# A change to a kernel

A Trainium2 kernel in Tile. Each change is traced through the code before it is run; then its result is given, and at the end why.

## The inputs

From the reference program:

~~~python
D_MODEL = 1024
BATCH = 1
SEQ = 256
DEPTH = 2
N_MIXERS = 2
N_A_LAYERS = (DEPTH + N_MIXERS - 1) // N_MIXERS
N_B_LAYERS = DEPTH // N_MIXERS
D_FF = 4 * D_MODEL
RMS_EPS = 1e-6
ROPE_THETA = 10000.0
N_MOD = 6
D_RNN = 1280
LRU_BLOCKS = 5
LRU_BLOCK = D_RNN // LRU_BLOCKS
CONV_WIDTH = 4
LRU_C = 8.0
N_HEADS = 16
HEAD_DIM = D_MODEL // N_HEADS
KV_DIM = HEAD_DIM
IDX_HEADS = 8
IDX_DIM = 64
TOPK_MAX = 256
Q_BLOCK = 128
B_WIDTHS = (N_HEADS * HEAD_DIM, KV_DIM, KV_DIM, IDX_HEADS * IDX_DIM, IDX_DIM, IDX_HEADS)
B_IN = sum(B_WIDTHS)
B_SPLITS = tuple(int(v) for v in np.cumsum(B_WIDTHS)[:-1])
GRID_W = 64
NA_HEADS = 8
NA_HEAD_DIM = 64
NA_WIN_ROWS = 8
NA_WIN_COLS = 16
NA_WIDTH = NA_HEADS * NA_HEAD_DIM
MLA_HEADS = 8
MLA_Q_RANK = 384
MLA_KV_RANK = 256
MLA_NOPE_DIM = 64
MLA_ROPE_DIM = 32
MLA_V_DIM = 64
MLA_WIDTH = MLA_HEADS * MLA_V_DIM
ROPE_BASE = 10000.0
N_EXPERTS = 16
EC_CAPACITY = 2
EXPERT_FF = 1024
PLE_DIM = 256
IN_COLS = sum(IN_SPLITS)
def setup_inputs(seed=0):
    out = dict(first_inputs(seed))
    for name, value in second_inputs(seed + 1).items():
        if name != "x":
            out[name + "_2"] = value
    return out
def setup_inputs(seed=0):
    import zlib
    import numpy as np
    out = dict(_drawn_inputs(seed))
    spreads = {}
    factors = {'norm_mix_g': 2.783,
     'norm_ffn_g': 2.921,
     'a_conv_b': 3.345,
     'a_gate_r_b': 8.0,
     'a_gate_i_b': 7.833,
     'b_q_norm_g': 8.0,
     'b_k_norm_g': 8.0,
     'norm_mix_2': 7.951,
     'na_rpb_2': 8.0,
     'mla_q_norm_2': 8.0,
     'mla_kv_norm_2': 8.0,
     'norm_moe_2': 7.766,
     'norm_ple_2': 8.0,
     'norm_final_2': 5.653}
    for name, (base, spread) in spreads.items():
        noise = np.random.default_rng([zlib.crc32(name.encode()), seed]).standard_normal(out[name].shape)
        drawn = base * np.exp(spread * noise) if base else spread * noise
        out[name] = __import__('jax').numpy.asarray(drawn.astype(out[name].dtype))
    for name, factor in factors.items():
        out[name] = (out[name] * factor).astype(out[name].dtype)
    return out
~~~

## The kernel

This version passes the check below. Parts that the changes do not touch are left out, as marked.

~~~python
from contextlib import ExitStack
import numpy as np
import concourse.bass as bass
import concourse.tile as tile
from concourse import mybir
from concourse._compat import with_exitstack
F32 = mybir.dt.float32
F32R = mybir.dt.float32r
AF = mybir.ActivationFunctionType
ALU = mybir.AluOpType
AX = mybir.AxisListType
PSUM = bass.MemoryType.PSUM
D = 1024
T = 256
# ... lines 15 to 66 left out
def _layout(inp):
# ... lines 68 to 109 left out
    ci = np.clip(c2[None] - cq[:, None] + 15, 0, 30)
    rl = np.arange(2)
    e = np.arange(6)
    ri = (e[None] - 2) - rl[:, None] + 7
    z = a["na_rpb_2"][:, :, ri][..., ci]
    z = np.where(inside, z, np.float32(NEG))
# ... lines 116 to 120 left out
    o["norm_final"] = np.broadcast_to(a["norm_final_2"][None], (128, D))
    return {k: np.ascontiguousarray(v) for k, v in o.items()}
# ... lines 123 to 162 left out
def body(ctx: ExitStack, tc, A, out, dbg=None):
    nc = tc.nc
    ve, sc, gp, pe = nc.vector, nc.scalar, nc.gpsimd, nc.tensor
    ctx.enter_context(tc.manual_schedule())
    fix = ctx.enter_context(tc.tile_pool(name="fix", bufs=1))
# ... lines 168 to 172 left out
    act = [fix.tile([128, 8, T], F32R, name=f"act{i}") for i in range(2)]
    act2 = [fix.tile([128, 8, T], F32R, name=f"act2{i}") for i in range(2)]
# ... lines 175 to 177 left out
    modc = fix.tile([128, 2, 48], F32, name="modc")
    condR = fix.tile([128, NK, 32], F32, name="condR")
    sml = fix.tile([128, 512], F32, name="sml")
    selT = fix.tile([128, T], F32, name="selT")
    ones_row = fix.tile([16, T], F32, name="ones_row")
    gp.memset(ones_row, 1.0)
# ... lines 184 to 198 left out
    def mark(nm):
        MARKS.append((nm, counted["n"]))
    def tmp():
        return tmpp.tile([128, 512], F32, name="tmp")
# ... lines 203 to 205 left out
    def psA():
        return psp.tile([128, 512], F32, name="psA")
    def psW():
        return psp.tile([128, 512], F32, name="psW")
# ... lines 210 to 212 left out
    def VC(name, i=0, n=None):
        o, w = COLS[name]
        return col[:, o + i:o + (w if n is None else i + n)]
    ident = C("ident")
    plan = []
    def load(key, *parts):
        plan.append((key, parts))
    def load_cols(key, src, c0, n):
# ... lines 221 to 229 stand in the diff
    def load_ffn(l):
        for j in range(16):
# ... lines 232 to 244 stand in the diff
    load_cols(("bin", 0), A["b_w_in"], 0, 200)
    for i in range(3):
        load_k512(("bin", 1 + i), A["b_w_in"], 200 + 512 * i)
    load_ada(1, 1)
    for i in range(4):
        load_rows(("bout", i), A["b_w_out"], 2 * i, 2)
    load_ada(1, 2)
    load_ffn(1)
    for l in range(2):
        w = A["w_in_2"][l]
        for i in range(4):
            load_cols(("naqk", l, i), w, 256 * i, 256)
        load_k512(("nav", l), w, 1024)
        for i, n in enumerate((256, 256, 160)):
            load_cols(("lat", l, i), w, 1536 + 256 * i, n)
        for i, n in enumerate((512, 256)):
            load(("wq", l, i), (V3(3, n), A["mla_wq_up_2"][l][:, 512 * i:512 * i + n].rearrange("(k p) n -> p k n", p=128)))
        load_rows(("wkv", l), A["mla_wkv_up_2"][l], 0, 2)
        for i in range(8):
            load_cols(("gate", l, i), w, 2208 + 256 * i, 256)
        for nm in ("na", "mla"):
            for i in range(2):
                load((nm + "o", l, i), (V3(4, 512), A[f"w_{nm}_o_2"][l][:, 512 * i:512 * i + 512]
                                        .rearrange("(k p) n -> p k n", p=128)))
        for i in range(4):
            load_rows(("wout", l, i), A["w_out_2"][l], 2 * i, 2)
        for e in range(16):
            if e == 12:
                load_rows(("plew", l), A["ple_w_2"][l], 0, 2)
            for nm in ("1", "3", "2"):
                for i in range(4):
                    load_rows(("moe" + nm, l, e, i), A[f"moe_w{nm}_2"][l, e], 2 * i, 2)
        for i in range(4):
            load_rows(("pleg", l, i), A["ple_gate_w_2"][l], 2 * i, 2)
    sc.dma_start(out=col, in_=A["cols"])
    sc.dma_start(out=con, in_=A["consts"])
    gp.dma_start(out=xt, in_=A["x"].rearrange("(t p) d -> p t d", p=128))
# ... lines 282 to 289 left out
    def pieces_cols(key):
        for f in range(2):
            piece_cols(key, f, 256, f == 1)
    def pieces_rows(key):
        for i in range(2):
            piece_row(key, i, i == 1)
# ... lines 296 to 298 left out
                piece(key + (i,), lambda s, j=j: V3(4, 512)(s)[:, 2 * j:2 * j + 2, :], j == 1)
    def pieces_ffn(l):
        for n in range(34):
            if n < 32:
                piece_cols(("f1", l, n // 2), n % 2, 256, n % 2 == 1)
            if n >= 2:
                piece_row(("f2", l, (n - 2) // 2), n % 2, n % 2 == 1)
# ... lines 306 to 320 stand in the diff
    for i in range(4):
        piece(("bin", 0), lambda s, i=i: V3(NK, 200)(s)[:, 2 * i:2 * i + 2, :], i == 3)
    for i in range(3):
        pieces_k512(("bin", 1 + i))
    barriers.add(len(pieces))
    for i in range(4):
        pieces_rows(("bout", i))
    barriers.add(len(pieces))
    pieces_ffn(1)
    for l in range(2):
        for i in range(4):
            pieces_cols(("naqk", l, i))
        pieces_k512(("nav", l))
        for i in range(2):
            pieces_cols(("lat", l, i))
        piece_cols(("lat", l, 2), 0, 160, False)
        piece_cols(("lat", l, 2), 1, 160, True, 32)
        for i, nf in enumerate((2, 1)):
# ... lines 339 to 342 left out
        for i in range(8):
            pieces_cols(("gate", l, i))
        for nm in ("nao", "mlao"):
            for i in range(2):
                for f in range(2):
                    piece((nm, l, i), lambda s, f=f: V3(4, 512)(s)[:, :, f * 256:f * 256 + 256], f == 1)
        for i in range(4):
            pieces_rows(("wout", l, i))
        barriers.add(len(pieces))
        for i in range(4):
            pieces_rows(("pleg", l, i))
        barriers.add(len(pieces))
    ready = {}
    pos = {"split": 0, "use": 0}
    def split_next():
# ... lines 358 to 365 left out
        sc.activation(out=h, in_=src, func=AF.Copy)
        ve.tensor_tensor(out=lw, in0=src, in1=h.bitcast(F32), op=ALU.subtract)
# ... lines 368 to 371 left out
    def use_piece(key):
        i = pos["use"]
        assert pieces[i][0] == key, (pieces[i][0], key)
        while pos["split"] <= i:
            split_next()
        while pos["split"] < len(pieces) and pos["split"] <= i + LOOK and pieces[pos["split"]][0] in st.where:
            if any(i < b <= pos["split"] for b in barriers):
                break
            split_next()
        pos["use"] += 1
        return ready.pop(i)
    def look_ahead():
        i = pos["use"]
        while pos["split"] < len(pieces) and pos["split"] < i + LOOK + 1 and pieces[pos["split"]][0] in st.where:
            split_next()
    def mm3(ps, s_hi, s_lo, m_hi, m_lo, first, last):
        pe.matmul(ps, s_hi, m_hi, start=first, stop=False)
        pe.matmul(ps, s_lo, m_hi, start=False, stop=False)
        pe.matmul(ps, s_hi, m_lo, start=False, stop=last)
    def ws(ps, key, rhs, c0=0, pc=None):
        wh, wl = pc if pc is not None else use_piece(key)
        k = wh.shape[1]
        for i in range(k):
            sl = slice(c0, c0 + 128)
            mm3(ps, wh[:, i, sl], wl[:, i, sl], rhs[0][:, i, :], rhs[1][:, i, :], i == 0, i == k - 1)
    def wm(banks, key, lhs, k0, ktot, kl=None):
        wh, wl = use_piece(key)
        kk, ncol = wh.shape[1], wh.shape[2]
        kl = k0 if kl is None else kl
        for i in range(kk):
            k = k0 + i
            for tt in range(NT):
                xh = lhs[0][:, kl + i, tt * 128:tt * 128 + 128]
                xl = lhs[1][:, kl + i, tt * 128:tt * 128 + 128]
                for n, b in enumerate(banks[tt]):
                    w = min(512, ncol - 512 * n)
                    mm3(b[:, 0:w], xh, xl, wh[:, i, 512 * n:512 * n + w], wl[:, i, 512 * n:512 * n + w],
                        k == 0, k == ktot - 1)
    def rstd_of(ss, n, width):
        v = small(width)
        ve.tensor_scalar(out=v, in0=ss, scalar1=1.0 / n, scalar2=EPS, op0=ALU.mult, op1=ALU.add)
        r = small(width)
        gp.tensor_tensor(out=r, in0=v, in1=mhalf[:, 0:width], op=ALU.pow)
        return r
    def newton_rsqrt(y, v, t):
        ve.tensor_scalar(out=y.bitcast(mybir.dt.int32), in0=v.bitcast(mybir.dt.int32), scalar1=-0.5,
                         scalar2=1597463007.0, op0=ALU.mult, op1=ALU.add)
# ... lines 419 to 424 left out
    def norm_x():
        ss = small(4)
        for tt in range(NT):
            if tt == 0:
                sc.activation(out=xn[:, tt], in_=xt[:, tt], func=AF.Square, accum_out=ss[:, tt:tt + 1])
# ... lines 430 to 437 left out
    def split_to(hi, lo, ps, a=None, b=None):
        n = ps.shape[-1]
        t = tmp()[:, 0:n]
        if a is None:
            sc.activation(out=hi, in_=ps, func=AF.Copy)
            ve.tensor_tensor(out=lo, in0=ps, in1=hi.bitcast(F32), op=ALU.subtract)
            return
        if b is None:
            sc.activation(out=hi, in_=ps, func=AF.Copy, scale=a)
            ve.scalar_tensor_tensor(out=lo, in0=ps, scalar=a, in1=hi.bitcast(F32), op0=ALU.mult, op1=ALU.subtract)
            return
        sc.activation(out=hi, in_=ps, func=AF.Identity, scale=a, bias=b)
        ve.tensor_scalar(out=t, in0=ps, scalar1=a, scalar2=b, op0=ALU.mult, op1=ALU.add)
        gp.tensor_tensor(out=lo, in0=t, in1=hi.bitcast(F32), op=ALU.subtract)
    def transpose_x(dst, a, b):
        for c2 in range(4):
            ps = psW()
# ... lines 455 to 458 left out
            for c in (2 * c2, 2 * c2 + 1):
                o = (c % 2) * 256
                split_to(dst[0][:, c, :], dst[1][:, c, :], ps[:, o:o + 256], a[:, c:c + 1],
                         None if b is None else b[:, c:c + 1])
    def transpose_to(dst, c0, src, nch):
        for c2 in range(nch // 2):
            ps = psW()
# ... lines 466 to 469 left out
            k = c0 + 2 * c2
            split_to(dst[0][:, k:k + 2, :].rearrange("p k t -> p (k t)"),
                     dst[1][:, k:k + 2, :].rearrange("p k t -> p (k t)"), ps)
    def dump(i):
        if dbg is not None:
            gp.dma_start(out=dbg[i].rearrange("(t p) d -> p t d", p=128), in_=xt)
    cond = VC("cond")
    sig = small(8)
    sc.activation(out=sig, in_=cond, func=AF.Sigmoid)
    ve.tensor_tensor(out=cond, in0=cond, in1=sig, op=ALU.mult)
    ve.tensor_copy(condR, cond.unsqueeze(2).broadcast_to([128, NK, 32]))
    mhalf = sml[:, 0:4]
    gp.memset(mhalf, -0.5)
    gp.memset(sml[:, 4:5], 1.0)
    def ada_mm(l, g):
        ps = psW()
        for k in range(NK):
            w = st.get(("ada", l, g, k))
            for q in range(4):
                pe.matmul(ps[32 * q:32 * q + 32, :], condR[:, k, :], w[:, 512 * q:512 * q + 512],
                          start=k == 0, stop=k == NK - 1, tile_position=(0, 32 * q))
            st.done(("ada", l, g, k))
        t = tmp()
        sc.activation(out=t, in_=ps, func=AF.Copy)
# ... lines 494 to 503 stand in the diff
        a = sml[:, 416 + 8 * (v // 2):424 + 8 * (v // 2)]
        ve.scalar_tensor_tensor(out=a, in0=modv(l, v), scalar=1.0, in1=g, op0=ALU.add, op1=ALU.mult)
        return a
    grow = [misc[:, 3072 + 1024 * i:4096 + 1024 * i] for i in range(2)]
    def g_rows(l, v, dst):
        for n in range(2):
            ps = psW()
            for c in range(4):
                k = 8 * v + 4 * n + c
                pe.matmul(ps[:, c * 128:c * 128 + 128], modc[:, l, k:k + 1].broadcast_to([128, 128]), ident,
                          start=True, stop=True)
            sc.activation(out=dst[:, 512 * n:512 * n + 512], in_=ps, func=AF.Copy)
    def add_out(banks, g):
        for tt in range(NT):
            for n in range(2):
                sl = slice(512 * n, 512 * n + 512)
                if g is None:
                    ve.tensor_tensor(out=xt[:, tt, sl], in0=banks[tt][n], in1=xt[:, tt, sl], op=ALU.add)
                elif isinstance(g, float):
                    ve.scalar_tensor_tensor(out=xt[:, tt, sl], in0=banks[tt][n], scalar=g, in1=xt[:, tt, sl],
                                            op0=ALU.mult, op1=ALU.add)
                else:
                    t = tmp()
                    ve.tensor_tensor(out=t, in0=banks[tt][n], in1=g[:, sl], op=ALU.mult)
                    ve.tensor_tensor(out=xt[:, tt, sl], in0=t, in1=xt[:, tt, sl], op=ALU.add)
    def ffn(l, hold=0):
        banks = [[psA(), psA()], [psA(), psA()]]
        hid = {}
        for n in range(34):
            if n < 32:
                ps = psW()
                ws(ps[:, 0:256], ("f1", l, n // 2), act)
                t = tmp()
# ... lines 537 to 539 left out
                gp.tensor_tensor(out=s, in0=r, in1=r, op=ALU.mult)
                sc.activation(out=act2[0][:, slot, :], in_=r, func=AF.Square)
                ve.tensor_tensor(out=act2[1][:, slot, :], in0=s, in1=act2[0][:, slot, :].bitcast(F32), op=ALU.subtract)
            if n >= 2:
                m = n - 2
                pc = use_piece(("f2", l, m // 2))
                for tt in range(NT):
                    xh = act2[0][:, m % 8, tt * 128:tt * 128 + 128]
                    xl = act2[1][:, m % 8, tt * 128:tt * 128 + 128]
                    for nn in range(2):
                        sl = slice(512 * nn, 512 * nn + 512)
                        mm3(banks[tt][nn], xh, xl, pc[0][:, 0, sl], pc[1][:, 0, sl], m == 0, m == 31)
            if n == 25 and hold:
                st.hold(hold)
        return banks
    def second(l):
# ... lines 556 to 559 left out
        gp.dma_start(out=misc[:, 2048:5120], in_=A["na_z"][l])
        look_ahead()
        transpose_x(act, VC("norm_mix_2", 8 * l, 8), None)
        naq_t = s0[:, 0:1024].rearrange("p (c t) -> p c t", t=T)
        nak_t = s0[:, 1024:2048].rearrange("p (c t) -> p c t", t=T)
# ... lines 565 to 569 left out
        q_t = s4[:, 0:2048].rearrange("p (h t) -> p h t", t=T)
        k_t = s5[:, 0:2048].rearrange("p (h t) -> p h t", t=T)
        ga = s0[:, 0:2048].rearrange("p (c t) -> p c t", t=T)
        gb = s2[:, 0:2048].rearrange("p (c t) -> p c t", t=T)
        ones = sml[:, 4:5]
        rsq = sml[:, 96:100]
        krope = sml[:, 128:192].rearrange("p (t n) -> p t n", t=NT)
        mx = sml[:, 192:208].rearrange("p (h t) -> p h t", t=NT)
        rsum = sml[:, 208:224].rearrange("p (t h) -> p t h", t=NT)
        mark('naqk')
        for j in range(4):
            ps = psW()
            ws(ps[:, 0:256], ("naqk", l, j // 2), act)
            sc.activation(out=naq_t[:, j, :], in_=ps[:, 0:256], func=AF.Copy, scale=0.125)
        for j in range(4):
            ps = psW()
            ws(ps[:, 0:256], ("naqk", l, 2 + j // 2), act)
            sc.activation(out=nak_t[:, j, :], in_=ps[:, 0:256], func=AF.Copy)
        def na_s(h):
            o = 64 * (h % 2)
            ps = psW()
# ... lines 591 to 593 left out
            t = tmp()
            for tt in range(NT):
                sl = slice(256 * tt, 256 * tt + 256)
                e = 128 if tt == 0 else 0
                ve.tensor_tensor_reduce(out=t[:, sl], in0=ps[:, sl], in1=na_z[:, h, e:e + 256], scale=1.0,
                                        scalar=-3.0e38, op0=ALU.add, op1=ALU.max, accum_out=mx[:, h, tt:tt + 1])
            ve.tensor_scalar(out=mx[:, h, :], in0=mx[:, h, :], scalar1=-1.0, scalar2=None, op0=ALU.mult)
            for tt in range(NT):
                sl = slice(256 * tt, 256 * tt + 256)
                sc.activation(out=t[:, sl], in_=t[:, sl], func=AF.Exp, bias=mx[:, h, tt:tt + 1],
                              accum_out=rsum[:, tt, h:h + 1])
            prob[h] = t
        def ml_s(h):
            ps = psW()
# ... lines 608 to 610 left out
            t = tmp()
            ve.tensor_reduce(out=mx[:, h, :], in_=ps.rearrange("p (t s) -> p t s", t=NT), axis=AX.X, op=ALU.max)
            ve.tensor_scalar(out=mx[:, h, :], in0=mx[:, h, :], scalar1=-(96.0 ** -0.5), scalar2=None, op0=ALU.mult)
            for tt in range(NT):
                sl = slice(256 * tt, 256 * tt + 256)
# ... lines 616 to 618 left out
        def att_t(h):
# ... lines 620 to 625 left out
            pt = tmp()
# ... lines 627 to 631 left out
        def att_pv(h, val):
            pt = prob.pop((h, "t"))
# ... lines 634 to 672 left out
        def f_krope():
            ps = psW()
            pc = use_piece(("lat", l, 2))
# ... lines 676 to 712 left out
        def f_wkv(f):
            ps = [psW(), psW()]
            up(ps, use_piece(("wkv", l)), 3, 512, 2)
            for tt in range(NT):
                v = ps[tt].rearrange("p (h e) -> p h e", e=128)
                sc.activation(out=k_n[:, tt, 4 * f:4 * f + 4, 0:64], in_=v[:, :, 0:64], func=AF.Copy,
                              scale=rsq[:, 2 + tt:3 + tt])
# ... lines 720 to 732 left out
        def f_gate(i):
            dst = ga if i < 8 else gb
# ... lines 735 to 781 left out
        for nm, src, g in (("nao", oa, ga), ("mlao", ob, gb)):
            for f in range(4):
                pc = use_piece((nm, l, f // 2))
# ... lines 785 to 796 left out
        banks = [[psA(), psA()], [psA(), psA()]]
# ... lines 798 to 804 left out
        gp.dma_start(out=wr, in_=A["w_router"][l])
# ... lines 806 to 820 left out
        sc.activation(out=xnh, in_=xn, func=AF.Copy)
        ps = psW()
# ... lines 823 to 831 left out
        ve.tensor_reduce(out=nm_, in_=psv, axis=AX.X, op=ALU.max)
        ve.tensor_tensor(out=lg, in0=psv, in1=nm_.unsqueeze(2).broadcast_to([128, NT, 16]), op=ALU.subtract)
        sc.activation(out=lg, in_=lg, func=AF.Exp)
        ve.tensor_reduce(out=rs, in_=lg, axis=AX.X, op=ALU.add)
        ve.reciprocal(rs, rs)
        ve.tensor_tensor(out=aff, in0=lg, in1=rs.unsqueeze(2).broadcast_to([128, NT, 16]), op=ALU.mult)
        ps = psW()
# ... lines 839 to 847 left out
        ve.tensor_tensor(out=xnl, in0=xn, in1=xnh.bitcast(F32), op=ALU.subtract)
        ve.tensor_scalar(out=mk, in0=af_t, scalar1=-0.5, scalar2=None, op0=ALU.is_lt)
        w1_ = tmp()
        cum, sl_ = w1_[0:16, 0:256], w1_[0:16, 256:512]
        ve.tensor_tensor_scan(out=cum, data0=ones_row[0:16, :], data1=mk, initial=0.0, op0=ALU.mult, op1=ALU.add)
        ve.tensor_tensor(out=sl_, in0=cum, in1=mk, op=ALU.mult)
        ve.tensor_scalar(out=sl_, in0=sl_, scalar1=-1.0, scalar2=None, op0=ALU.add)
        ps = psW()
# ... lines 856 to 879 left out
        def scatter_mat(g):
            es = slice(4 * g, 4 * g + 4)
            t = tmp()
# ... lines 883 to 886 left out
            ps = psW()
# ... lines 888 to 890 left out
        mark('gather')
        gather(0)
        for e in range(16):
            mark(f'e{e}')
            g, el = e // 4, e % 4
            x_ = xg[g % 2]
            ph = psW()
            for j, nm in enumerate(("1", "3")):
                for i in range(4):
                    key = ("moe" + nm, l, e, i)
# ... lines 901 to 907 left out
                if j == 0:
                    hs = tmp()
# ... lines 910 to 915 left out
            ps = psW()
            for j in range(2):
                pe.transpose(ps[:, 128 * j:128 * j + 128], hs[:, 256 + 128 * j:384 + 128 * j], ident)
            ht = tmp()
            sc.activation(out=ht[:, 0:256], in_=ps[:, 0:256], func=AF.Copy)
            po = psW()
# ... lines 922 to 931 left out
            for q in range(4):
                if q % 2:
                    ve.tensor_copy(o4[32 * el:32 * el + 32, 256 * q:256 * q + 256], po[32 * q:32 * q + 32, 0:256])
                else:
                    sc.activation(out=o4[32 * el:32 * el + 32, 256 * q:256 * q + 256], in_=po[32 * q:32 * q + 32, 0:256],
                                  func=AF.Copy)
# ... lines 938 to 941 left out
            if el == 3:
                banks = [[psA(), psA()], [psA(), psA()]]
                for tt in range(NT):
                    for n in range(2):
                        pe.matmul(banks[tt][n], selT[:, 128 * tt:128 * tt + 128], o4[:, 512 * n:512 * n + 512],
                                  start=True, stop=True)
                add_out(banks, None)
            if e == 13:
                hold = st.take(2)
                pw = hold[0][:, 0:2048].rearrange("p (t d) -> p t d", t=NT)
                pT = hold[1][:, 0:512].rearrange("p (k t) -> p k t", t=T)
                gp.dma_start(out=pT, in_=A["pT"][l].rearrange("(k p) t -> p k t", p=128))
                w = V3(2, 1024)(st.get(("plew", l)))
                banks = [[psA(), psA()], [psA(), psA()]]
                for tt in range(NT):
                    for n in range(2):
                        for k in range(2):
                            pe.matmul(banks[tt][n], pT[:, k, 128 * tt:128 * tt + 128], w[:, k, 512 * n:512 * n + 512],
                                      start=k == 0, stop=k == 1)
                        sc.activation(out=pw[:, tt, 512 * n:512 * n + 512], in_=banks[tt][n], func=AF.Copy)
                st.done(("plew", l))
        dump(5 + 3 * l)
        mark('ple')
        r = norm_x()
        scale_x(r)
        look_ahead()
        transpose_x(act, VC("norm_ple_2", 8 * l, 8), None)
        banks = [[psA(), psA()], [psA(), psA()]]
        for k in range(8):
            wm(banks, ("pleg", l, k // 2), act, k, 8)
        for tt in range(NT):
            for n in range(2):
                sl = slice(512 * n, 512 * n + 512)
                t = tmp()
                sc.activation(out=t, in_=banks[tt][n], func=AF.Tanh, scale=0.5)
# ... lines 977 to 979 left out
            st.held += hold
        else:
            st.give(hold)
        dump(6 + 3 * l)
    r = norm_x()
    scale_x(r)
# ... lines 986 to 991 stand in the diff
    sc.activation(out=tb_, in_=tb_, func=AF.Exp)
    ve.tensor_scalar(out=tc_, in0=tb_, scalar1=2.0, scalar2=None, op0=ALU.add)
    ve.reciprocal(tc_, tc_)
    ve.tensor_tensor(out=tb_, in0=tb_, in1=tc_, op=ALU.mult)
    ve.tensor_tensor(out=tc_, in0=tb_, in1=tb_, op=ALU.mult)
    ve.tensor_scalar(out=c8, in0=tc_, scalar1=1.0 / 15, scalar2=1.0 / 13, op0=ALU.mult, op1=ALU.add)
    for d in (11, 9, 7, 5, 3, 1):
        ve.tensor_tensor(out=c8, in0=c8, in1=tc_, op=ALU.mult)
        ve.tensor_scalar(out=c8, in0=c8, scalar1=1.0 / d, scalar2=None, op0=ALU.add)
    ve.tensor_tensor(out=c8, in0=c8, in1=tb_, op=ALU.mult)
    ve.tensor_scalar(out=c8, in0=c8, scalar1=2.0, scalar2=None, op0=ALU.mult)
# ... lines 1003 to 1009 stand in the diff
    hA = gain_cols(0, 1, VC("norm_mix_g", 0, 8))
    transpose_x(act, hA, modv(0, 0))
    held = st.take(4)
    class Chunks:
        def __init__(self, at, where):
            self.at, self.where = at, where
        def __call__(self, c, n=1):
            i = self.at + c
            s = self.where[i // 8]
            return s[:, (i % 8) * T:(i % 8 + n) * T].rearrange("p (c t) -> p c t", t=T)
    bx = Chunks(0, [misc[:, 0:2048], misc[:, 2048:3072]])
    bg, br_, bi_ = Chunks(0, held), Chunks(10, held), Chunks(20, held)
# ... lines 1022 to 1047 stand in the diff
        sc.activation(out=xb[:, :, 4:4 + T], in_=px.rearrange("p (c t) -> p c t", t=T), func=AF.Copy)
        for f in range(2):
            c = 2 * n + f
            o = bx(c)[:, 0, :]
            ve.tensor_scalar(out=o, in0=xb[:, f, 1:1 + T], scalar1=VC("conv_w", c, 1), scalar2=VC("conv_b", c, 1),
                             op0=ALU.mult, op1=ALU.add)
# ... lines 1054 to 1105 stand in the diff
    transpose_x(act, fA, modv(0, 3))
    mark('ffn0')
    banks = ffn(0)
    add_out(banks, grow[1])
    dump(1)
    r = norm_x()
    scale_x(r)
    mark('ada10')
    st.hold(5)
    ada_mm(1, 0)
    held = st.take(5)
    look_ahead()
    hA = gain_cols(1, 1, VC("norm_mix_g", 8, 8))
# ... lines 1119 to 1121 left out
    q_t = s3[:, 0:2048].rearrange("p (c t) -> p c t", t=T)
    qi_n = s1[:, 0:1024].rearrange("p (t h e) -> p t h e", t=NT, e=64)
    qi_t = s1[:, 1024:2048].rearrange("p (c t) -> p c t", t=T)
# ... lines 1125 to 1147 left out
    gp.dma_start(out=gq, in_=A["qk_g"])
    dc = C("dsa_c").rearrange("p (t n) -> p t n", t=NT)
    dsn = C("dsa_s").rearrange("p (t n) -> p t n", t=NT)
    for tt in range(NT):
        for (cc, ss, o) in ((cq, sq, 0), (ck, sk, 64)):
            gp.tensor_tensor(out=cc[:, tt], in0=dc[:, tt], in1=gq[:, o:o + 64], op=ALU.mult)
            gp.tensor_tensor(out=ss[:, tt, 0:32], in0=dsn[:, tt, 0:32], in1=gq[:, o + 32:o + 64], op=ALU.mult)
            gp.tensor_tensor(out=ss[:, tt, 32:64], in0=dsn[:, tt, 32:64], in1=gq[:, o:o + 32], op=ALU.mult)
    def rope(dst, src, c, s, H):
        n = H * 64
        t1 = tmp()[:, 0:n].rearrange("p (h e) -> p h e", e=64)
        t2 = tmp()[:, 0:n].rearrange("p (h e) -> p h e", e=64)
        def bc(x):
            return x.unsqueeze(1).broadcast_to([128, H, x.shape[-1]])
        ve.tensor_tensor(out=t1, in0=src, in1=bc(c), op=ALU.mult)
        ve.tensor_tensor(out=t2[:, :, 0:32], in0=src[:, :, 32:64], in1=bc(s[:, 0:32]), op=ALU.mult)
        ve.tensor_tensor(out=t2[:, :, 32:64], in0=src[:, :, 0:32], in1=bc(s[:, 32:64]), op=ALU.mult)
        ve.tensor_tensor(out=dst, in0=t1, in1=t2, op=ALU.add)
    mark('dsa_in')
    banks = [[psA()], [psA()]]
    for i in range(4):
        wm(banks, ("bin", 0), act, 2 * i, 8)
    for tt in range(NT):
        sc.activation(out=kk_n[:, tt, 0:200], in_=banks[tt][0][:, 0:200], func=AF.Copy)
    banks = [[psA()], [psA()]]
    for i in range(4):
        wm(banks, ("bin", 1, i // 2), act, 2 * i, 8)
    for tt in range(NT):
        sc.activation(out=qi_n[:, tt].rearrange("p h e -> p (h e)"), in_=banks[tt][0], func=AF.Copy)
    ksq = tmp()
    for tt in range(NT):
        ve.tensor_scalar(out=wv[:, tt], in0=kk_n[:, tt, 64:72], scalar1=8.0 ** -0.5, scalar2=None, op0=ALU.mult)
# ... lines 1180 to 1182 left out
        ve.scalar_tensor_tensor(out=ksq[:, tt * 64:tt * 64 + 64], in0=kk_n[:, tt, 72:136], scalar=1.0,
                                in1=kk_n[:, tt, 72:136], op0=ALU.mult, op1=ALU.mult, accum_out=kvr[:, tt:tt + 1])
    ve.tensor_scalar(out=kv2, in0=kvr, scalar1=1.0 / 64, scalar2=EPS, op0=ALU.mult, op1=ALU.add)
    gp.tensor_tensor(out=kv3, in0=kv2, in1=mhalf[:, 0:2], op=ALU.pow)
    ps = psW()
    for tt in range(NT):
        pe.transpose(ps[:, tt * 128:tt * 128 + 128], dup[:, tt].rearrange("p u n -> p (u n)"), ident)
    sc.activation(out=ki_t, in_=ps[:, 0:256], func=AF.Copy)
    for c2 in range(2):
        ps = psW()
# ... lines 1193 to 1196 left out
        sc.activation(out=qi_t[:, 2 * c2:2 * c2 + 2, :].rearrange("p c t -> p (c t)"), in_=ps, func=AF.Copy)
    def span(tt):
        return 128 * (tt + 1)
    def index_head(tt, h):
        ps = psW()
# ... lines 1202 to 1205 left out
        t = tmp()[:, 0:n]
        sc.activation(out=t, in_=ps[:, 0:n], func=AF.Relu, scale=0.125)
# ... lines 1208 to 1215 left out
        ve.tensor_tensor(out=work[:, tt, 0:n], in0=score[:, tt, 0:n], in1=causal[:, tt, 0:n], op=ALU.add)
# ... lines 1217 to 1219 left out
        ve.tensor_scalar(out=work[:, tt, 0:n], in0=work[:, tt, 0:n], scalar1=-2.0e38, scalar2=NEG,
                         op0=ALU.is_gt, op1=ALU.mult)
        ve.tensor_tensor(out=work[:, tt, 0:n], in0=work[:, tt, 0:n], in1=causal[:, tt, 0:n], op=ALU.add)
    bq = [[[psA()], [psA()]], None]
    step = 0
    for i in range(4):
        wm(bq[0], ("bin", 2, i // 2), act, 2 * i, 8)
# ... lines 1227 to 1229 left out
    for tt in range(NT):
        sc.activation(out=q_n[:, tt, 0:8].rearrange("p h e -> p (h e)"), in_=bq[0][tt][0], func=AF.Copy)
    bq[1] = [[psA()], [psA()]]
    for i in range(4):
        wm(bq[1], ("bin", 3, i // 2), act, 2 * i, 8)
    for tt in range(NT):
        sc.activation(out=q_n[:, tt, 8:16].rearrange("p h e -> p (h e)"), in_=bq[1][tt][0], func=AF.Copy)
    for tt in range(NT):
        rope(dup2[:, tt, 0:1, :], kk_n[:, tt, 72:136].unsqueeze(1), ck[:, tt], sk[:, tt], 1)
        ve.tensor_scalar(out=dup2[:, tt, 0, :], in0=dup2[:, tt, 0, :], scalar1=kv3[:, tt:tt + 1], scalar2=None, op0=ALU.mult)
        ve.tensor_copy(dup2[:, tt, 1, :], dup2[:, tt, 0, :])
    ps = psW()
    for tt in range(NT):
        pe.transpose(ps[:, tt * 128:tt * 128 + 128], dup2[:, tt].rearrange("p u n -> p (u n)"), ident)
    sc.activation(out=k_t, in_=ps[:, 0:256], func=AF.Copy)
    for tt in range(NT):
        select(tt)
    for tt in range(NT):
        for hh in range(2):
            t = tmp()
            src = q_n[:, tt, 8 * hh:8 * hh + 8]
            gp.tensor_tensor(out=t.rearrange("p (h e) -> p h e", e=64), in0=src, in1=src, op=ALU.mult)
# ... lines 1252 to 1254 left out
    ve.tensor_scalar(out=vq, in0=rqf, scalar1=1.0 / 64, scalar2=EPS, op0=ALU.mult, op1=ALU.add)
    newton_rsqrt(rqf, vq, nt_)
    ve.tensor_scalar(out=rqf, in0=rqf, scalar1=0.125, scalar2=None, op0=ALU.mult)
# ... lines 1258 to 1261 left out
    for c2 in range(4):
        ps = psW()
        for c in range(2):
            for tt in range(NT):
                h = 4 * c2 + 2 * c
                pe.transpose(ps[:, c * 256 + tt * 128:c * 256 + tt * 128 + 128],
                             q_n[:, tt, h:h + 2, :].rearrange("p h e -> p (h e)"), ident)
        sc.activation(out=q_t[:, 2 * c2:2 * c2 + 2, :].rearrange("p c t -> p (c t)"), in_=ps, func=AF.Copy)
    mark('ada11')
    ada_mm(1, 1)
    g_rows(1, 2, grow[0])
    look_ahead()
    prob = {}
    o_ps = {}
    def dsa_s(tt, h):
        n = span(tt)
        o = 64 * (h % 2)
        ps = psW()
        pe.matmul(ps[:, 0:n], q_t[o:o + 64, h // 2, tt * 128:tt * 128 + 128], k_t[o:o + 64, 0:n], start=True, stop=True)
        t = tmp()
        ve.tensor_tensor_reduce(out=t[:, 0:n], in0=ps[:, 0:n], in1=work[:, tt, 0:n], scale=1.0, scalar=-3.0e38,
                                op0=ALU.add, op1=ALU.max, accum_out=tmx[:, tt, h:h + 1])
        ve.scalar_tensor_tensor(out=tmx[:, tt, h:h + 1], in0=tmx[:, tt, h:h + 1], scalar=-1.0, in1=rq[:, tt, h:h + 1],
                                op0=ALU.mult, op1=ALU.mult)
        sc.activation(out=t[:, 0:n], in_=t[:, 0:n], func=AF.Exp, scale=rq[:, tt, h:h + 1], bias=tmx[:, tt, h:h + 1],
                      accum_out=rsum[:, tt, h:h + 1])
        prob[tt, h] = t
    def dsa_pv(tt, h):
        n = span(tt)
        t = prob.pop((tt, h))
        ps = psW()
        for kc in range(tt + 1):
            pe.transpose(ps[:, kc * 128:kc * 128 + 128], t[:, kc * 128:kc * 128 + 128], ident)
        pt = tmp()
        ve.tensor_copy(pt[:, 0:n], ps[:, 0:n])
        if h % 8 == 0:
            o_ps[tt] = psA()
        o = 64 * (h % 8)
        for kc in range(tt + 1):
            pe.matmul(o_ps[tt][:, o:o + 64], pt[:, kc * 128:kc * 128 + 128], kk_n[:, kc, 136:200],
                      start=kc == 0, stop=kc == tt)
        if h % 8 == 7:
            hs = slice(h - 7, h + 1)
            ri = small(8)
            ve.reciprocal(ri, rsum[:, tt, hs])
# ... lines 1307 to 1309 left out
    mark('dsa_att')
    todo = [(tt, h) for h in range(16) for tt in range(NT)]
    for i in range(len(todo) + 2):
        if i < len(todo):
            dsa_s(*todo[i])
        if i >= 2:
            dsa_pv(*todo[i - 2])
    mark('dsa_out')
    transpose_to(act, 0, o_n, 8)
    st.give(held)
    ada_mm(1, 2)
    fA = gain_cols(1, 4, VC("norm_ffn_g", 8, 8))
    g_rows(1, 5, grow[1])
    banks = [[psA(), psA()], [psA(), psA()]]
    for k in range(8):
        wm(banks, ("bout", k // 2), act, k, 8)
    add_out(banks, grow[0])
    dump(2)
    r = norm_x()
    scale_x(r)
    look_ahead()
    transpose_x(act, fA, modv(1, 3))
    mark('ffn1')
    banks = ffn(1, 6)
    add_out(banks, grow[1])
# ... lines 1335 to 1338 left out
    gp.dma_start(out=nf, in_=A["norm_final"])
    r = norm_x()
    for tt in range(NT):
        for n in range(2):
            sl = slice(512 * n, 512 * n + 512)
# ... lines 1344 to 1346 left out
_INS = ["x", "cols", "consts", "ada_w", "a_w_in", "a_gates", "a_w_out", "b_w_in", "qk_g", "b_w_out", "ffn_w1", "ffn_w2",
        "pT", "w_in_2", "na_z", "mla_wq_up_2", "mla_wkv_up_2", "w_na_o_2", "w_mla_o_2", "w_out_2", "w_router",
        "moe_w1_2", "moe_w3_2", "moe_w2_2", "ple_gate_w_2", "ple_w_2", "norm_final"]
def kernel(**inputs):
# ... lines 1351 to 1360 left out
    out = nc.dram_tensor("out_0_dram", (T, D), F32, kind="ExternalOutput").ap()
# ... lines 1362 to 1364 left out
    return np.asarray(r.results[0]["out_0_dram"]).reshape(1, T, D)
~~~

## The check

Each version is built for the chip and then run in the instruction-level simulator with its race detector on. The run must end, and the outputs must be finite and agree with the reference within bounds. A version can fail by a data race, a semaphore race, a deadlock, NaN or inf, wrong values, a read of memory that it has not written, or a refusal by the build. The simulator fills memory that was never written with NaN and refuses most reads of bytes that still belong to an earlier tile. Tile gives a tile its slot at its first write; tiles of one tag take their slots in the order in which the code first writes them, while other ready work may be reordered; a deadlock over slots is found when the kernel is built. The race detector takes semaphore waits and drains, with what follows from them, as order. Queue order serves between TensorE's matmuls and transposes, except in the row-tile case below; on another engine it does not order a compute instruction's write after an earlier compute instruction's read, whatever the distance. It also counts as data races, when nothing orders them, two engines on one PSUM bank and 32-partition quadrant, reads included; two matmuls from different row tiles of one tiling mode into one bank and quadrant; and two Pool instructions in which different Q7 cores both read or both write the same 16 partitions, the cores being counted from each operand's start partition. A wait on an engine's compute instruction covers its earlier compute instructions. Most reads of SBUF or PSUM bytes last written under another tensor's name are refused, padding included.

## Change 1, to the kernel above

~~~diff
--- before.py
+++ after.py
@@ -221,9 +221,13 @@
         load(key, (V3(NK, n), src[:, c0:c0 + n].rearrange("(k p) n -> p k n", p=128)))
     def load_rows(key, src, k0, k):
         load(key, (V3(k, src.shape[1]), rows(src, k0, k)))
+    ADA = ((0, 1), (3, 4), (2, 5))
     def load_ada(l, g):
         for k in range(NK):
-            load(("ada", l, g, k), (lambda s: s, A["ada_w"][l][128 * k:128 * k + 128, 2048 * g:2048 * g + 2048]))
+            w = A["ada_w"][l][128 * k:128 * k + 128, :]
+            a, b = ADA[g]
+            load(("ada", l, g, k), (lambda s: s.rearrange("p (v n) -> p v n", v=2),
+                                    w.rearrange("p (v n) -> p v n", n=1024)[:, a:b + 1:b - a, :]))
     def load_k512(key, src, c0):
         for i in range(2):
             load(key + (i,), (V3(4, 512), src[512 * i:512 * i + 512, c0:c0 + 512].rearrange("(k p) n -> p k n", p=128)))
@@ -232,13 +236,16 @@
             load_cols(("f1", l, j), A["ffn_w1"][l], 256 * j, 256)
             load_rows(("f2", l, j), A["ffn_w2"][l], 2 * j, 2)
     load_ada(0, 0)
-    for n in range(5):
-        load_cols(("ain", n, 0), A["a_w_in"][n], 0, 256)
-        load_cols(("ain", n, 1), A["a_w_in"][n], 256, 256)
-        load_rows(("ag", n), A["a_gates"][n], 0, 4)
-    load_ada(0, 1)
-    for i in range(5):
-        load_rows(("aout", i), A["a_w_out"], 2 * i, 2)
+    for n in range(8):
+        if n < 5:
+            load_cols(("ain", n, 0), A["a_w_in"][n], 0, 256)
+            load_cols(("ain", n, 1), A["a_w_in"][n], 256, 256)
+        if 1 <= n < 6:
+            load_rows(("ag", n - 1), A["a_gates"][n - 1], 0, 4)
+        if n == 6:
+            load_ada(0, 1)
+        if n >= 3:
+            load_rows(("aout", n - 3), A["a_w_out"], 2 * (n - 3), 2)
     load_ada(0, 2)
     load_ffn(0)
     load_ada(1, 0)
@@ -306,15 +313,15 @@
     def pieces_gates(n):
         for g in range(2):
             piece(("ag", n), lambda s, g=g: s[:, 512 * g:512 * g + 512].rearrange("p (k c) -> p k c", c=256), g == 1)
-    for n in range(5):
-        pieces_cols(("ain", n, 0))
-        pieces_cols(("ain", n, 1))
-        if n:
+    barriers = set()
+    for n in range(8):
+        if n < 5:
+            pieces_cols(("ain", n, 0))
+            pieces_cols(("ain", n, 1))
+        if 1 <= n < 6:
             pieces_gates(n - 1)
-    pieces_gates(4)
-    barriers = set()
-    for i in range(5):
-        pieces_rows(("aout", i))
+        if n >= 3:
+            pieces_rows(("aout", n - 3))
     barriers.add(len(pieces))
     pieces_ffn(0)
     barriers.add(len(pieces))
@@ -494,10 +501,11 @@
         pt = psW()
         for j in range(4):
             pe.transpose(pt[:, j * 128:j * 128 + 128], t[:, j * 128:j * 128 + 128], ident)
+        a, b = ADA[g]
         ve.tensor_tensor(
-            out=modc[:, l, 16 * g:16 * g + 16].rearrange("p (q j) -> p q j", j=4),
-            in0=pt.rearrange("p (j q i) -> p q j i", q=4, i=32)[:, :, :, 0],
-            in1=VC("ada_b", 48 * l + 16 * g, 16).rearrange("p (q j) -> p q j", j=4), op=ALU.add)
+            out=modc[:, l, :].rearrange("p (v q j) -> p v q j", q=2, j=4)[:, a:b + 1:b - a],
+            in0=pt.rearrange("p (j v q i) -> p v q j i", v=2, q=2, i=32)[:, :, :, :, 0],
+            in1=VC("ada_b", 48 * l, 48).rearrange("p (v q j) -> p v q j", q=2, j=4)[:, a:b + 1:b - a], op=ALU.add)
     def modv(l, v):
         return modc[:, l, 8 * v:8 * v + 8]
     def gain_cols(l, v, g):
@@ -986,6 +994,7 @@
     lam = VC("lam")
     c8 = sml[:, 16:26]
     nc8 = sml[:, 32:42]
+    c4 = sml[:, 448:458]
     ta_, tb_, tc_ = sml[:, 48:58], sml[:, 64:74], sml[:, 80:90]
     ve.tensor_scalar(out=ta_, in0=lam, scalar1=-1.0, scalar2=None, op0=ALU.mult)
     ve.tensor_tensor(out=tb_, in0=ta_, in1=lam, op=ALU.min)
@@ -1003,7 +1012,7 @@
     ve.tensor_scalar(out=ta_, in0=ta_, scalar1=0.0, scalar2=None, op0=ALU.max)
     ve.tensor_tensor(out=c8, in0=c8, in1=ta_, op=ALU.add)
     ve.tensor_scalar(out=nc8, in0=c8, scalar1=-8.0, scalar2=None, op0=ALU.mult)
-    ve.tensor_scalar(out=c8, in0=c8, scalar1=8.0, scalar2=None, op0=ALU.mult)
+    ve.tensor_scalar(out=c4, in0=c8, scalar1=4.0, scalar2=None, op0=ALU.mult)
     mark('ada00')
     st.hold(4)
     ada_mm(0, 0)
@@ -1022,26 +1031,14 @@
     xbp = [misc[:, 4096 + 520 * i:4616 + 520 * i].rearrange("p (c t) -> p c t", t=T + 4) for i in range(2)]
     for t in xbp:
         gp.memset(t[:, :, 0:4], 0.0)
-    mark('lru_in')
-    def lru_gates(n):
-        h = (n % 4) * 2
-        rhs = [a[:, h:h + 2, :] for a in act2]
-        for g, nm in enumerate(("br", "bi")):
-            pc = use_piece(("ag", n))
-            ps = psW()
-            for f in range(2):
-                ws(ps[:, f * 256:f * 256 + 256], None, rhs, c0=f * 128, pc=pc)
-            dst = br_ if g == 0 else bi_
-            for f in range(2):
-                sc.activation(out=dst(2 * n + f)[:, 0, :], in_=ps[:, f * 256:f * 256 + 256], func=AF.Sigmoid,
-                              bias=VC(nm, 2 * n + f, 1))
-        ve.tensor_tensor(out=bx(2 * n, 2), in0=bx(2 * n, 2), in1=bi_(2 * n, 2),
-                         op=ALU.mult)
-        for f in range(2):
-            c = 2 * n + f
-            sc.activation(out=bi_(c)[:, 0, :], in_=br_(c)[:, 0, :], func=AF.Tanh, scale=c8[:, c:c + 1])
-    for n in range(5):
-        px, pg = psA(), psA()
+    mark('lru')
+    banks = [[psA(), psA()], [psA(), psA()]]
+    hT2 = [[a[:, 2 * i:2 * i + 2, :] for a in act2] for i in range(4)]
+    pss = {}
+    def flat(x):
+        return x.rearrange("p c t -> p (c t)")
+    def lru_in(n):
+        px = psW()
         for f in range(2):
             ws(px[:, f * 256:f * 256 + 256], ("ain", n, 0), act)
         xb = xbp[n % 2]
@@ -1054,52 +1051,84 @@
             for j in range(1, 4):
                 ve.scalar_tensor_tensor(out=o, in0=xb[:, f, 1 + j:1 + j + T], scalar=VC("conv_w", 10 * j + c, 1),
                                         in1=o, op0=ALU.mult, op1=ALU.add)
-        h = (n % 4) * 2
-        sc.activation(out=act2[0][:, h:h + 2, :], in_=bx(2 * n, 2), func=AF.Copy)
-        ve.tensor_tensor(out=act2[1][:, h:h + 2, :], in0=bx(2 * n, 2),
-                         in1=act2[0][:, h:h + 2, :].bitcast(F32), op=ALU.subtract)
+        pss["g"] = psW()
         for f in range(2):
-            ws(pg[:, f * 256:f * 256 + 256], ("ain", n, 1), act)
-        sc.activation(out=bg(2 * n, 2), in_=pg.rearrange("p (c t) -> p c t", t=T), func=AF.Copy)
-        if n:
-            lru_gates(n - 1)
-    lru_gates(4)
-    mark('ada01')
-    ada_mm(0, 1)
+            ws(pss["g"][:, f * 256:f * 256 + 256], ("ain", n, 1), act)
+        h = hT2[n % 2]
+        sc.activation(out=h[0], in_=bx(2 * n, 2), func=AF.Copy)
+        gp.tensor_tensor(out=h[1], in0=bx(2 * n, 2), in1=h[0].bitcast(F32), op=ALU.subtract)
+    def lru_gate(n):
+        t = tmp()
+        z = tmp()
+        gbf = flat(bg(2 * n, 2))
+        sc.activation(out=gbf, in_=pss["g"], func=AF.Copy)
+        sc.activation(out=t, in_=gbf, func=AF.Square)
+        ve.tensor_scalar(out=t, in0=t, scalar1=0.044715, scalar2=1.0, op0=ALU.mult, op1=ALU.add)
+        gp.tensor_tensor(out=z, in0=t, in1=gbf, op=ALU.mult)
+        sc.activation(out=z, in_=z, func=AF.Tanh, scale=float(np.sqrt(2.0 / np.pi)))
+        ve.scalar_tensor_tensor(out=gbf, in0=z, scalar=1.0, in1=gbf, op0=ALU.add, op1=ALU.mult)
+    def lru_ri(n):
+        for g, nm in enumerate(("br", "bi")):
+            pc = use_piece(("ag", n))
+            ps = psW()
+            for f in range(2):
+                ws(ps[:, f * 256:f * 256 + 256], None, hT2[n % 2], c0=f * 128, pc=pc)
+            dst = br_ if g == 0 else bi_
+            for f in range(2):
+                sc.activation(out=dst(2 * n + f)[:, 0, :], in_=ps[:, f * 256:f * 256 + 256], func=AF.Sigmoid,
+                              bias=VC(nm, 2 * n + f, 1))
+        gp.tensor_tensor(out=bx(2 * n, 2), in0=bx(2 * n, 2), in1=bi_(2 * n, 2), op=ALU.mult)
+    def lru_a(n):
+        for f in range(2):
+            c = 2 * n + f
+            sc.activation(out=bi_(c)[:, 0, :], in_=br_(c)[:, 0, :], func=AF.Exp, scale=nc8[:, c:c + 1])
+        for f in range(2):
+            c = 2 * n + f
+            sc.activation(out=br_(c)[:, 0, :], in_=br_(c)[:, 0, :], func=AF.Tanh, scale=c4[:, c:c + 1])
+    def lru_b(n):
+        r_, a_, u_, g_ = [flat(z(2 * n, 2)) for z in (br_, bi_, bx, bg)]
+        sc.activation(out=r_, in_=r_, func=AF.Sqrt)
+        ve.scalar_tensor_tensor(out=r_, in0=a_, scalar=1.0, in1=r_, op0=ALU.add, op1=ALU.mult)
+        ve.tensor_tensor(out=u_, in0=u_, in1=r_, op=ALU.mult)
+        for f in range(2):
+            c = 2 * n + f
+            ve.tensor_tensor_scan(out=br_(c)[:, 0, :], data0=bi_(c)[:, 0, :], data1=bx(c)[:, 0, :], initial=0.0,
+                                  op0=ALU.mult, op1=ALU.add)
+        gp.tensor_tensor(out=g_, in0=g_, in1=r_, op=ALU.mult)
+    def lru_y(n):
+        y = hT2[2 + n % 2]
+        sc.activation(out=y[0], in_=bg(2 * n, 2), func=AF.Copy, scale=0.5)
+        ve.scalar_tensor_tensor(out=flat(y[1]), in0=flat(bg(2 * n, 2)), scalar=0.5, in1=flat(y[0]).bitcast(F32),
+                                op0=ALU.mult, op1=ALU.subtract)
+    def lru_out(n):
+        for k in (2 * n, 2 * n + 1):
+            wm(banks, ("aout", n), hT2[2 + n % 2], k, 10, kl=k % 2)
+    for n in range(8):
+        if n < 5:
+            lru_in(n)
+        if 2 <= n < 7:
+            lru_b(n - 2)
+        if 1 <= n < 6:
+            lru_ri(n - 1)
+        if n < 5:
+            lru_gate(n)
+        if 1 <= n < 6:
+            lru_a(n - 1)
+        if 2 <= n < 7:
+            lru_y(n - 2)
+        if n == 6:
+            mark('ada01')
+            ada_mm(0, 1)
+        if n >= 3:
+            lru_out(n - 3)
+    mark('ada02')
+    ada_mm(0, 2)
     g_rows(0, 2, grow[0])
-    look_ahead()
-    for n in range(5):
-        for c in (2 * n, 2 * n + 1):
-            sc.activation(out=br_(c)[:, 0, :], in_=br_(c)[:, 0, :], func=AF.Exp, scale=nc8[:, c:c + 1])
-        t = tmp().rearrange("p (c t) -> p c t", t=T)
-        ve.tensor_scalar(out=t, in0=bi_(2 * n, 2), scalar1=1.0, scalar2=None, op0=ALU.add)
-        ve.reciprocal(t, t)
-        ve.tensor_tensor(out=t, in0=t, in1=bi_(2 * n, 2), op=ALU.mult)
-        ve.tensor_scalar(out=bi_(2 * n, 2), in0=t, scalar1=2.0, scalar2=1.0e-34, op0=ALU.mult, op1=ALU.max)
-    for n in range(5):
-        sc.activation(out=bg(2 * n, 2), in_=bg(2 * n, 2), func=AF.Gelu_apprx_tanh)
-    mark('lru_out')
-    banks = [[psA(), psA()], [psA(), psA()]]
-    for n in range(5):
-        sc.activation(out=bi_(2 * n, 2), in_=bi_(2 * n, 2), func=AF.Sqrt)
-        ve.tensor_tensor(out=bx(2 * n, 2), in0=bx(2 * n, 2), in1=bi_(2 * n, 2), op=ALU.mult)
-        for c in (2 * n, 2 * n + 1):
-            ve.tensor_tensor_scan(out=bi_(c)[:, 0, :], data0=br_(c)[:, 0, :], data1=bx(c)[:, 0, :], initial=0.0,
-                                  op0=ALU.mult, op1=ALU.add)
-        ve.tensor_tensor(out=bg(2 * n, 2), in0=bg(2 * n, 2), in1=bi_(2 * n, 2), op=ALU.mult)
-        ya = act if n < 4 else act2
-        cy = slice(2 * (n % 4), 2 * (n % 4) + 2)
-        sc.activation(out=ya[0][:, cy, :], in_=bg(2 * n, 2), func=AF.Copy)
-        ve.tensor_tensor(out=ya[1][:, cy, :], in0=bg(2 * n, 2), in1=ya[0][:, cy, :].bitcast(F32), op=ALU.subtract)
-        for k in (2 * n, 2 * n + 1):
-            wm(banks, ("aout", k // 2), ya, k, 10, kl=k % 8)
     st.give(held)
     add_out(banks, grow[0])
     dump(0)
     r = norm_x()
     scale_x(r)
-    mark('ada02')
-    ada_mm(0, 2)
     fA = gain_cols(0, 4, VC("norm_ffn_g", 0, 8))
     g_rows(0, 5, grow[1])
     look_ahead()
~~~

### Trace

1. The diff, hunk by hunk.
- `load_ada`: group g of layer l now brings columns of vectors `ADA[g]` = (0,1), (3,4), (2,5), where it brought 2048 consecutive columns. Touches stream slots only.
- Plan order: `ain`, `ag`, `aout` are interleaved over n = 0..7, with `load_ada(0, 1)` at n == 6.
- Piece order: interleaved likewise; `barriers` is created earlier.
- `ada_mm` end: writes `modc[:, l]` at vectors a and b, and takes the bias from the same vectors.
- `c4` at `sml[:, 448:458]`: receives 4 times c8; c8 keeps its unscaled value.
- LRU body: four `psA` banks are taken early, px and pg move to `psW`, `act2` is cut into four pairs of chunks, and the gate arithmetic is new.
- Tail: `ada_mm(0, 2)` runs before `g_rows(0, 2, ...)` and before `st.give(held)`.

2. Load geometry. `w.rearrange("p (v n) -> p v n", n=1024)` is [128, 6, 1024]. For g=0 the slice 0:2:1 gives 0,1; for g=1, 3:5:1 gives 3,4; for g=2, 2:6:3 gives 2,5. Each has two vectors, 2048 elements, matching the `v=2` view of the slot. `ada_mm` reads `w[:, 512*q:...]`, so q = 0,1 are the halves of a and q = 2,3 the halves of b.

3. Evacuation geometry. Quadrant q of `ps` holds 512 outputs, replicated over 32 partitions. After the four transposes, column 128j + 32q + i of `pt` holds output 128j + p of quadrant q. Splitting q as (v q) gives [p, 2, 2, 4] after `[..., 0]`. The output is `modc[:, l]` as (v q j) = 6·2·4 = 48, sliced to two v: also [p, 2, 2, 4]. The bias slice matches. VectorE has one PSUM input here, which is legal.

4. Which modc vectors exist when they are read, layer 0? `ada_mm(0, 0)` writes 0,1, and `gain_cols(0, 1, ...)` and `modv(0, 0)` read those. `ada_mm(0, 1)` at n == 6 writes 3,4; `ada_mm(0, 2)` writes 2,5; then `g_rows(0, 2)`, `gain_cols(0, 4)`, `g_rows(0, 5)` and `modv(0, 3)` follow. Layer 0 closes.

5. The same question for layer 1, whose code the diff leaves as it was. `ada_mm(1, 0)` writes 0,1 for `gain_cols(1, 1, ...)`. At `mark('ada11')` stand:
`ada_mm(1, 1)` then `g_rows(1, 2, grow[0])`.
Under the old grouping g=1 wrote columns 16..31, vectors 2 and 3. Now it writes 3 and 4, columns 24..39. `g_rows(1, 2)` has v=2 and k = 16 + 4n + c, so it reads `modc[:, 1, 16]` to `modc[:, 1, 23]`. Those come from group 2, and `ada_mm(1, 2)` stands only after `mark('dsa_out')`. Layer 0's writes cannot supply them, since they go to `modc[:, 0]`. `modc` is a `fix` tile with its own bytes, and no printed line presets it. The eight columns are therefore unwritten at this read. Since `modc` has other written parts, nothing about the tile as a whole stops the read.

6. What follows from that read. The matmul's stationary operand is `modc[:, l, k:k + 1].broadcast_to([128, 128])` and its moving operand is `ident`. Every product of NaN with 1 or 0 is NaN, so each of the 128 columns is NaN. ScalarE copies it to `grow[0]`. After `bout`, `add_out(banks, grow[0])` multiplies the banks by it and adds into `xt`; all of `xt` becomes NaN. The later `ada_mm(1, 2)` does not recompute `grow[0]`: only `g_rows(1, 5, grow[1])` follows it.

7. Does anything earlier fail? Use order of pieces in the loop: trip 0 uses ain 0; trip 1 ain 1, ag 0; trip 3 ain 3, ag 2, aout 0; trip 6 `ada_mm(0, 1)` then aout 3; trip 7 aout 4. The piece list gives ain n, ag n−1, aout n−3, identical, so the assert in `use_piece` holds. The plan puts ada (0,1) at n == 6 before aout 3, as it is used. The stream's slot code is left out, so its depth is not judged.

8. PSUM in the loop. `banks` holds four `psA`. Trip n takes `psW` for px, pg, and two in `lru_ri`; pg is read in `lru_gate(n)` after those two. Four `psW` tiles a trip, px included; pg has to stay live over the two in `lru_ri`. The pool's depth is in left-out lines; four `psA` live together and eight banks in all are compatible with four of `psW`. GpSimd's new operands are `bx`, `h`, `t`, `z`, `gbf`, `g_`, `r_`: all SBUF. `gbf` is first copied from PSUM by ScalarE, so GpSimd never touches PSUM.

9. `act2` pairs. Input n uses pair n%2 and is read by `lru_ri(n)` in trip n+1. In that trip `lru_in(n+1)` writes the other pair first, and pair n%2 is rewritten only in trip n+2. `lru_y(n)` writes pair 2 + n%2 in trip n+2 and `lru_out(n)` reads it in trip n+3, after `lru_y(n+1)` has written the other. `kl=k % 2` gives 0 and 1 inside a two-chunk pair. Accumulation starts at k=0 and stops at k=9 in the four dedicated banks; closes.

10. Arithmetic. With s the unscaled value and r the gate, a = exp(−8sr) and tanh(4sr) = (1−a)/(1+a), so sqrt(1−a²) = (1+a)·sqrt(tanh(4sr)), as `lru_b` forms it. `lru_ri` multiplies `bx` by `bi_` before `lru_a` overwrites `bi_`, and `lru_a` reads `br_` for Exp before its Tanh in place. The scan then writes h into `br_` from `bi_` and `bx`. The GELU factor (1+tanh) gets its 0.5 in `lru_y`. Chunk pairs start at even indices 0, 10, 20, so none crosses a slot of eight. No fault.

11. `c4` at 448:458 lies past 416:424 and 432:440, the `gain_cols` vectors. Where `small` allocates is left out, so its overlap with `c4` is not judged.

12. Weighing. The LRU rewrite holds wherever it is printed. The certain fault is the layer 1 caller that kept the old grouping: vector 2 is read one group too early, on every schedule. Its origin is an unwritten read, but those bytes belong to no earlier tile, so the stated simulator supplies NaN rather than refusing them, and that NaN is first met in the `g_rows(1, 2)` matmul and carried to the output. The forecast is NaN, with an unwritten-read report as the near alternative.

Verdict before the run: it produces NaN or inf (chance of passing: 3 in 100).

### Result

The version read memory that it had not written, or went out of bounds.

~~~text
RuntimeError: Attempt to read data for sbuf tensor modc_80 (id: 14) accessed memory that's uninitialized
~~~

## Trying a fix

Step 5 found it: modc_80 is `modc`, and its unwritten columns 16 to 23 of layer 1 are read by `g_rows(1, 2, grow[0])` before `ada_mm(1, 2)` writes them. The read must follow that call; group 1's own vectors, 3 and 4, are needed only later.

~~~diff
--- before.py
+++ after.py
@@ -1299,5 +1299,4 @@
     mark('ada11')
     ada_mm(1, 1)
-    g_rows(1, 2, grow[0])
     look_ahead()
     prob = {}
@@ -1348,4 +1347,5 @@
     st.give(held)
     ada_mm(1, 2)
+    g_rows(1, 2, grow[0])
     fA = gain_cols(1, 4, VC("norm_ffn_g", 8, 8))
     g_rows(1, 5, grow[1])
~~~

Group 2 now fills vectors 2 and 5 before either is read, and `grow[0]` is still written before `add_out(banks, grow[0])`. Stream order stays the same; the two `psW` tiles of `g_rows` only move later, and the life of `grow[0]` shortens. What remains is a fault hidden behind the first: values spoiled if `small` reaches `c4` at 448:458, or a bound missed by the new gate arithmetic. Both rest on left-out lines, so a pass is likely. Chance of passing: 86 in 100.

The patched version passed the check.

The pass confirms that the moved `g_rows(1, 2, grow[0])` cures the fault in the simulator; the patched version was not run on a chip. It keeps the whole change and gives up only the early place of that call, ahead of the `dsa_att` work. Another place to mend is `ADA` and its loads, with vector 2 back in group 1, but that would take back part of the regrouping. The forecast's doubts about `small` and the gate arithmetic did not come true. Of the two, only the place of `small` rests on left-out lines of the kernel; the new gate arithmetic itself stands in the diff.

## Why change 1 failed

The rule that decides the case is that a column of `modc` must be written before it is read, in each layer: the check refuses most reads of memory that the version has not written, this one included. In the kernel before the change, group 1 covered `16 * g:16 * g + 16`, columns 16 to 31, so vector 2 was ready when `g_rows(1, 2, grow[0])` ran.

By the code a chip would be harmed too (not run): `grow[0]` would be built from leftover SBUF bytes and never rebuilt, so `add_out(banks, grow[0])` would scale the `bout` banks of layer 1 by them and add the products into `xt`.

The trace in hindsight. The trace had the right cause, but not the manner of failure: NaN was forecast, with an unwritten-read report as the near alternative, and the run was refused at the read. Step 5 decided it.

False steps:
- Step 5: "nothing about the tile as a whole stops the read" holds for the tile as a whole, but not for the eight columns read. The run was refused at the read of unwritten bytes of `modc`.
- Step 12: "supplies NaN rather than refusing them". It refused; step 6's NaN spread was not reached.
- Step 8: the list of new GpSimd operands omits `bi_`, read in `lru_ri`; it is in SBUF too.

The stream depth (7), PSUM pool depth (8) and the place of `small` (11) rested on left-out lines. The patched version keeps the whole LRU rewrite and passed, so in the simulator these doubts caused no failure.

To carry over. When a change regroups which vectors each call computes, list for every layer's callers the columns written before each read, including callers that the diff leaves untouched.
